# A change to a kernel

A Trainium2 kernel in raw Bass. Each change is traced through the code before it is run; then its result is given, and at the end why.

## The inputs

From the reference program:

~~~python
D_MODEL = 1024
BATCH = 1
SEQ = 512
DEPTH = 4
N_MIXERS = 3
N_NSA = (DEPTH + 2) // 3
N_SGU = (DEPTH + 1) // 3
N_POOL = DEPTH // 3
RMS_EPS = 1e-6
LN_EPS = 1e-5
NEG_INF = -1e30
FORCE_SCORE = 1e9
NSA_HEADS = 16
NSA_KV_GROUPS = 4
NSA_HPG = NSA_HEADS // NSA_KV_GROUPS
NSA_HEAD_DIM = D_MODEL // NSA_HEADS
CMP_BLOCK = 32
CMP_STRIDE = 16
CMP_HIDDEN = 4 * NSA_HEAD_DIM
SEL_BLOCK = 64
SEL_TOPN = 16
WINDOW = 512
NSA_QBLOCK = 64
NSA_IN = NSA_HEADS * NSA_HEAD_DIM + 6 * NSA_KV_GROUPS * NSA_HEAD_DIM + 3 * NSA_HEADS
ROPE_THETA = 500000.0
ROPE_DIM = NSA_HEAD_DIM // 4
SGU_GROUPS = 8
SGU_WIDTH = D_MODEL
SGU_GROUP_DIM = SGU_WIDTH // SGU_GROUPS
SGU_CHUNK = 128
POOL_WINDOWS = (2, 4, 8, 16)
POOL_GROUPS = len(POOL_WINDOWS)
POOL_WIDTH = D_MODEL
POOL_GROUP_DIM = POOL_WIDTH // POOL_GROUPS
FFN_HIDDEN = -(-8 * D_MODEL // (3 * 256)) * 256
kernel_name = 'hybrid_nsa_gmlp_pool_swiglu_trunk'
~~~

The reference program's inputs, by name, type and shape:

~~~text
x: float32 [1, 512, 1024]
positions: int32 [1, 512]
mix_norm: float32 [4, 1024]
ffn_norm: float32 [4, 1024]
final_norm: float32 [1024]
nsa_w_in: float32 [2, 1024, 2608]
nsa_cmp_pos_k: float32 [2, 32, 64]
nsa_cmp_k_w1: float32 [2, 2048, 256]
nsa_cmp_k_w2: float32 [2, 256, 64]
nsa_cmp_pos_v: float32 [2, 32, 64]
nsa_cmp_v_w1: float32 [2, 2048, 256]
nsa_cmp_v_w2: float32 [2, 256, 64]
nsa_w_out: float32 [2, 1024, 1024]
sgu_w_in: float32 [1, 1024, 2048]
sgu_ln_g: float32 [1, 1024]
sgu_ln_b: float32 [1, 1024]
sgu_w_s: float32 [1, 8, 128, 128]
sgu_b_s: float32 [1, 8, 128]
sgu_w_out: float32 [1, 1024, 1024]
pool_w_in: float32 [1, 1024, 1024]
pool_w_grp: float32 [1, 4, 256, 256]
pool_scale: float32 [1, 1024]
pool_w_out: float32 [1, 1024, 1024]
ffn_w_gate_up: float32 [4, 1024, 5632]
ffn_w_down: float32 [4, 2816, 1024]
~~~

## The kernel

This version passes the check below. Parts that the changes do not touch are left out, as marked.

~~~python
from contextlib import ExitStack
import numpy as np
import concourse.bass as bass
from concourse import mybir
F32 = mybir.dt.float32
F32R = mybir.dt.float32r
BF16 = mybir.dt.bfloat16
I32 = mybir.dt.int32
ALU = mybir.AluOpType
ACT = mybir.ActivationFunctionType
AX = mybir.AxisListType
P = 128
S = 512
D = 1024
MT = D // P
TT = S // P
HEADS, GROUPS, DH = 16, 4, 64
NCMP = 32
# ... lines 19 to 21 left out
RING = 4
# ... lines 23 to 26 left out
RMS_EPS, LN_EPS, NEG = 1e-6, 1e-5, -1e30
ROPE_THETA, ROPE_DIM = 500000.0, 16
# ... lines 29 to 31 left out
(KC, VC, KS, KWIN, W1K, W1V, W2, Q, GATE, V, NSA_OUT) = (0, 2, 4, 6, 8, 12, 16, 17, 25, 26, 30)
SGU_V, SGU_WS, SGU_U, SGU_OUT = 0, 8, 9, 17
POOL_Z, POOL_GRP, POOL_OUT = 0, 8, 10
TWO_PI = (6.28125, 0.0019340515136718750, 1.2556659146e-6)
# ... lines 36 to 41 stand in the diff
                  ("invf", 1), ("anyvalid", 1), ("corr", 4 * POOL_PAD)):
    PAR[_name] = _at
    _at += _n
PAR_COLS = _at
CON = {"ident": 0, "swap": 128, "causal": 256, "tril": 384, "cmask": 512, "end": 512 + TT * P}
# ... lines 47 to 61 left out
        self.norms = 2 * len(mixers) + 1
# ... lines 63 to 72 left out
VW = DH + 1
# ... lines 74 to 100 left out
def build(nc, x_in, positions, stream, params, consts, b_s, out, mixers=MIXERS):
    plan = Plan(mixers)
    ctx = ExitStack()
    with ctx:
        home = {}
        def sb(name, shape, dt):
            t = ctx.enter_context(nc.sbuf_tensor(name, shape, dt))
            home[name] = nc.sbuf_base - 4 * int(np.prod(shape[1:]))
            return t
        def over(name, shape, base, at):
            return nc.alloc_sbuf_tensor_at(name, shape, F32, offset=home[base] + 4 * at)
        def sem(name):
            return ctx.enter_context(nc.semaphore(name))
# ... lines 114 to 123 left out
        big = sb("big", [P, 2 * GROUPS * KCW], F32)
        tmp_all = sb("tmp", [P, TT * 2 * GROUPS * VW], F32)
        rstat = sb("rstat", [P, S + 2 * TT], F32)
        vstat = sb("vstat", [P, S + 2 * TT], F32)
        work = sb("work", [P, 2, S], F32)
        work2 = sb("work2", [P, 2, S], F32)
# ... lines 130 to 133 left out
        ident = sb("ident", [P, P], F32)
        tril = sb("tril", [P, P], BF16)
        ones = sb("ones", [P, P], F32R)
# ... lines 137 to 139 left out
        cmask_b = sb("cmask_b", [P, TT, P], BF16)
        kc_hi = sb("kc_hi", [P, P], F32R)
        kc_lo = sb("kc_lo", [P, P], F32R)
        gates = sb("gates", [P, TT, 3, HEADS], F32)
        nmax = sb("nmax", [P, 4, 4], F32)
# ... lines 145 to 150 stand in the diff
        vbd2 = over("vbd2", [P, 4 * VW], "sm_hi", S)
        vbd3 = over("vbd3", [P, 4 * VW], "sm_lo", S)
        bank = [ctx.enter_context(nc.psum_tensor(f"bank{i}", [P, S], F32)) for i in range(4)]
        pair = ctx.enter_context(nc.psum_tensor("bank45", [P, 2, S], F32))
        bank += [pair[:, 0, :], pair[:, 1, :]]
        bank += [ctx.enter_context(nc.psum_tensor(f"bank{i}", [P, S], F32)) for i in (6, 7)]
# ... lines 157 to 170 left out
        sq_hi = sm_hi[:, 0:2, :].rearrange("p a b -> p (a b)")
        sq_lo = sm_lo[:, 0:2, :].rearrange("p a b -> p (a b)")
# ... lines 173 to 176 left out
        bias_t = work[:, :, :].rearrange("p a b -> p (a b)")
# ... lines 178 to 183 stand in the diff
            return t[:, m, :] if type(m) is int else t[:, bass.ds(m, 1), :].rearrange("p o t -> p (o t)")
# ... lines 185 to 188 left out
        raw_full = [sem(f"raw_full{i}") for i in range(RAW)]
        par_full, con_full, pos_full, x_full, bs_full = (sem(n) for n in (
            "par_full", "con_full", "pos_full", "x_full", "bs_full"))
        out_done = sem("out_done")
        w_hi_ready, w_lo_ready = sem("w_hi_ready"), sem("w_lo_ready")
        block_done = sem("block_done")
# ... lines 195 to 203 stand in the diff
            "con_ready", "ones_ready", "rope_step", "rope_sin"))
        tab_ready = sem("tab_ready")
        rq_hi_ready, rq_lo_ready, swapped, rot_b, rotated = (sem(n) for n in (
            "rq_hi_ready", "rq_lo_ready", "swapped", "rot_b", "rotated"))
        kc_rows, key_hi_ready, key_lo_ready = sem("kc_rows"), sem("key_hi_ready"), sem("key_lo_ready")
        kc_pad = sem("kc_pad")
        cm_full, cm_hi_ready, cm_lo_ready = sem("cm_full"), sem("cm_hi_ready"), sem("cm_lo_ready")
        ch_full, ch_hi_ready = sem("ch_full"), sem("ch_hi_ready")
        kcmp_hi, vcmp_full = sem("kcmp_hi"), sem("vcmp_full")
        vbd_zero, vbd_ready, val_ones = sem("vbd_zero"), sem("vbd_ready"), sem("val_ones")
        gate_turned, gate_ready, gate_masked = sem("gate_turned"), sem("gate_ready"), sem("gate_masked")
        q_hi_ready, q_lo_ready = sem("q_hi_ready"), sem("q_lo_ready")
        score_ready, max_ready, cmax_ready, prob_ready = (sem(n) for n in (
            "score_ready", "max_ready", "cmax_ready", "prob_ready"))
        prob_t, pt_act, pt_dve, pv_done = sem("prob_t"), sem("pt_act"), sem("pt_dve"), sem("pv_done")
        den_step, cs_scaled, w_scaled, cs_added, osum_ready = (sem(n) for n in (
# ... lines 220 to 233 left out
        norm_of_mixer = lambda l: 2 * l
# ... lines 235 to 246 left out
        def wait_x(eng, n, m):
            if n == 0:
                eng.wait_ge(x_full, 16)
            else:
                eng.wait_ge(taken, plan.norm_blocks(n) + m + 1)
# ... lines 252 to 269 left out
            sp.wait_ge(out_done, 16 * MT)
# ... lines 271 to 287 stand in the diff
                    gp.wait_ge(kc_rows, 16 * a + 8 * (v + 1))
                    rows = bass.AP(tensor=big, offset=v * GROUPS * KCW + 2 * k0,
                                   ap=[[2 * GROUPS * KCW, P], [2, 4], [KCW, GROUPS], [16, NCMP]])
                    at = PAR["pos"] + 32 * plan.mixers[l][1] + 16 * v + k0
                    bias = bass.AP(tensor=par, offset=at, ap=[[PAR_COLS, P], [1, 4], [0, GROUPS], [0, NCMP]])
# ... lines 293 to 299 stand in the diff
                gp.memset(vbd3[:, :], 0.0).then_inc(vbd_zero, 1)
                gp.wait_ge(cm_lo_ready, 8 * (a + 1))
                gp.memset(vc_f[:, DH:VW], 1.0).then_inc(vbd_zero, 1)
                gp.wait_ge(vbd_zero, 4 * (a + 1))
                gp.wait_ge(vcmp_full, a + 1)
# ... lines 305 to 308 left out
            def attention(l, a):
                for i in range(ITEMS):
                    e = ITEMS * a + i
                    gp.wait_ge(cs_scaled, e + 1)
                    wait_past(gp, osum_t, e)
                    nc.gpsimd.tensor_tensor(osum, branch[:, 0, :], branch[:, 1, :], ALU.add).then_inc(cs_added, 1)
                    gp.wait_ge(w_scaled, e + 1)
                    gp.wait_ge(cs_added, e + 1)
# ... lines 317 to 327 left out
        def _(act):
            def split(b, slot=None):
# ... lines 330 to 332 left out
                act.wait_ge(raw_full[k], 16 * (nth + 1) if nth is not None else (b - k) * 8 + 16)
                if not (type(b) is int and b < RING):
                    act.wait_ge(block_done, b - RING + 1)
                nc.scalar.activation(w_hi[:, slot, :], raw[:, k, :], ACT.Copy).then_inc(w_hi_ready, 1)
            def split_after(b, slot):
                split(b + AHEAD, (slot + AHEAD) % RING)
# ... lines 339 to 350 stand in the diff
                with act.Fori(0, MT // RING) as i:
                    for k in range(RING):
                        split_after(i * RING + (b0 + k), (s0 + k) % RING)
                        xs_high(n, i * RING + k)
            def ffn(l):
                n = norm_of_ffn(l)
                def hidden_tile(t, b, slot, first=False):
# ... lines 358 to 363 stand in the diff
                    act.wait_ge(hid_full, t + 1)
                for p, tiles in enumerate(PARTS):
                    up, down = plan.part_block(l, p)
                    s0 = up % RING
                    t0 = HIDDEN_TILES * l + 8 * p
                    def pair(i):
                        for k in range(2):
                            hidden_tile(i * 2 + (t0 + k), i * 4 + (up + 2 * k), (s0 + 2 * k) % RING,
                                 p == 0 and k == 0 and type(i) is int)
                            nc.scalar.activation(hid_hi[:, bass.ds(i * 2 + k, 1), :], tmp[:, 3:4, :], ACT.Copy
# ... lines 374 to 380 stand in the diff
                        pair(i)
                    s0d = down % RING
                    with act.Fori(0, MT // RING) as i:
# ... lines 384 to 393 left out
            def nsa(l, a):
                B = plan.mix[l]
                n = norm_of_mixer(l)
                def post(j):
# ... lines 398 to 403 left out
                    for half in range(2):
                        g = 2 * (j % 2) + half
                        src = rt[64 * half:64 * half + 64, :]
                        if j < KS:
# ... lines 408 to 410 left out
                            nc.scalar.activation(kc2[0:64, v, g, 0:S], src, ACT.Copy).then_inc(kc_rows, 1)
                            nc.scalar.activation(kc2[64:128, v, g, 0:S - 1], src[:, 1:S], ACT.Copy
                                                 ).then_inc(kc_rows, 1)
                        else:
                            r = (j - KS) // 2
                            for h in (half, 1 - half):
                                nc.scalar.activation(key_hi[64 * h:64 * h + 64, r, g, :], src, ACT.Copy
                                                     ).then_inc(key_hi_ready, 1)
                def cm_high(c):
# ... lines 420 to 431 stand in the diff
                        post(j - 1)
# ... lines 433 to 479 left out
            def attention(l, a):
# ... lines 481 to 488 left out
                def exponents(p):
# ... lines 490 to 493 left out
                    else:
                        w = P * (t_of(i) + 1)
                        wait_past(act, prob_t, p0 + p - 3)
                        for j in range(n):
                            last = nc.scalar.activation(prob[:, p % 4, bass.ts(j, w)], bank[p % 2][:, bass.ts(j, w)],
                                                        ACT.Exp, bias=nmax[:, p % 4, j:j + 1])
                        last.then_inc(prob_ready, 1)
# ... lines 501 to 506 left out
                for s in range(STEPS):
# ... lines 508 to 513 left out
                            queries_high(a, i)
                    for i in items_at(s, LAST_W, OUT_T):
# ... lines 516 to 525 stand in the diff
                        split_after(b, b % RING)
                    if half == 0:
                        act.wait_ge(norm_step, 5 * (n + 1))
                    act.wait_ge(block_done, B + 4 * half + 4)
                    for t in range(TT):
                        src = bank[4 + t] if half else bank[(B + t) % RING]
                        nc.scalar.activation(sgu_v[:, t, bass.ts(half, S)], src[:, :],
                                             ACT.Gelu_apprx_tanh, scale=rcol[:, t, 0:1]).then_inc(v_gelu, 1)
                split_after(B + SGU_WS, (B + SGU_WS) % RING)
                act.wait_ge(ln_var, 1)
                nc.scalar.activation(lstd[:, 1, :], lstd[:, 0, :], ACT.Sqrt).then_inc(ln_std, 1)
                for m in range(MT):
# ... lines 538 to 540 left out
                    act.wait_ge(mix_full, m + 1)
                    nc.scalar.activation(mix_hi[:, m, :], tmp[:, 3, :], ACT.Copy).then_inc(mix_hi_ready, 1)
# ... lines 543 to 554 stand in the diff
                    if n % 4 == 0:
                        b = B + POOL_GRP + n // 4
# ... lines 557 to 569 left out
            nc.scalar.activation(ident[:, :], con[:, CON["ident"]:CON["ident"] + P], ACT.Copy).then_inc(con_ready, 1)
            nc.scalar.activation(tril[:, :], con[:, CON["tril"]:CON["tril"] + P], ACT.Copy).then_inc(con_ready, 1)
            nc.scalar.activation(swap[:, :], con[:, CON["swap"]:CON["swap"] + P], ACT.Copy).then_inc(con_ready, 1)
            nc.scalar.activation(ident_b[:, :], con[:, CON["ident"]:CON["ident"] + P], ACT.Copy
                                 ).then_inc(con_ready, 1)
            nc.scalar.activation(causal_b[:, :], con[:, CON["causal"]:CON["causal"] + P], ACT.Copy
                                 ).then_inc(con_ready, 1)
            nc.scalar.activation(cmask_b[:, :, :].rearrange("p a b -> p (a b)"),
                                 con[:, CON["cmask"]:CON["cmask"] + TT * P], ACT.Copy).then_inc(con_ready, 1)
            act.wait_ge(rope_step, ROPE_STEPS)
            nc.scalar.activation(rope[:, 1, :], tmp[:, 1, :], ACT.Sin).then_inc(rope_sin, 1)
            nc.scalar.activation(rope[:, 0, :], tmp[:, 2, :], ACT.Sin).then_inc(rope_sin, 1)
            a = 0
            for l, (kind, _) in enumerate(plan.mixers):
# ... lines 584 to 586 left out
                elif kind == "sgu":
                    sgu(l)
# ... lines 589 to 596 stand in the diff
                k = slot % RAW
                dve.wait_ge(w_hi_ready, b + 1)
                nc.vector.tensor_tensor(w_lo[:, slot, :], raw[:, k, :], f32(w_hi[:, slot, :]), ALU.subtract
# ... lines 600 to 602 left out
            def xs_low(n, m, at):
                dve.wait_ge(xs_hi_ready, at + 1)
# ... lines 605 to 613 stand in the diff
                nc.vector.tensor_tensor(t, y, y, ALU.mult).then_inc(sem_, 1)
                dve.wait_ge(sem_, base + 2)
                nc.vector.tensor_tensor(t, t, v, ALU.mult).then_inc(sem_, 1)
                dve.wait_ge(sem_, base + 3)
                nc.vector.tensor_scalar(t, t, -0.5, 1.5, ALU.mult, ALU.add).then_inc(sem_, 1)
                dve.wait_ge(sem_, base + 4)
                nc.vector.tensor_tensor(y, y, t, ALU.mult).then_inc(sem_, 1)
# ... lines 621 to 633 stand in the diff
            def out_projection(l):
                n, b0 = norm_of_ffn(l), plan.out_block(l)
                s0 = b0 % RING
                with dve.Fori(0, MT // RING) as i:
# ... lines 638 to 646 left out
            def ffn(l):
                n = norm_of_ffn(l)
                last = n + 1 == plan.norms - 1
                for p, tiles in enumerate(PARTS):
# ... lines 651 to 653 left out
                    def pair(i):
                        for k in range(2):
                            t, b, slot = i * 2 + (t0 + k), i * 4 + (up + 2 * k), (s0 + 2 * k) % RING
# ... lines 657 to 662 stand in the diff
                            split_after(b + 1, (slot + 1) % RING)
                            dve.wait_ge(block_done, b + 2)
                            nc.vector.tensor_tensor(tmp[:, 2, :], bank[(slot + 1) % RING][:, :], rrow, ALU.mult
# ... lines 666 to 673 left out
                            nc.vector.tensor_tensor(hid_lo[:, h, :], tmp[:, 3:4, :], f32(hid_hi[:, h, :]),
# ... lines 675 to 681 stand in the diff
                        pair(i)
                    s0d = down % RING
                    with dve.Fori(0, MT // RING) as i:
# ... lines 685 to 696 left out
            def nsa(l, a):
                B = plan.mix[l]
# ... lines 699 to 712 left out
                def finish(j):
# ... lines 714 to 731 left out
                    if j >= KS:
                        r = (j - KS) // 2
                        dve.wait_ge(rotated, rho + 1)
                        for half in range(2):
                            g = 2 * (j % 2) + half
                            src = rt[64 * half:64 * half + 64, :]
                            dve.wait_ge(key_hi_ready, 16 * a + 4 * (j - 4) + 2 * half + 1)
                            for h in (half, 1 - half):
                                nc.vector.tensor_tensor(key_lo[64 * h:64 * h + 64, r, g, :], src,
                                                        f32(key_hi[64 * half:64 * half + 64, r, g, :]),
                                                        ALU.subtract).then_inc(key_lo_ready, 1)
                def cm(c):
                    v = c // 4
                    dve.wait_ge(cm_full, 8 * a + c + 1)
                    dve.wait_ge(cm_hi_ready, 8 * a + c + 1)
# ... lines 747 to 753 stand in the diff
                    b, slot = B + j, (B + j) % RING
                    split_after(b, slot)
# ... lines 756 to 761 stand in the diff
                        dve.wait_ge(tab_ready, 2 * (a + 1))
# ... lines 763 to 898 left out
            def sgu(l):
                B, n = plan.mix[l], norm_of_mixer(l)
                def mask_weights():
                    b = B + SGU_WS
                    low = tril[:, :].unsqueeze(1).broadcast_to([P, 8, P])
                    dve.wait_ge(w_hi_ready, b + 1)
# ... lines 905 to 911 stand in the diff
                        if half == 0 and j == 2:
                            norm(n)
# ... lines 914 to 917 left out
                    for t in range(TT):
                        dve.wait_ge(v_gelu, 4 * half + t + 1)
                        nc.vector.bn_stats(bnst[:, t, half, :], sgu_v[:, t, bass.ts(half, S)]).then_inc(taken, 1)
# ... lines 921 to 925 left out
                nc.vector.tensor_scalar(lstd[:, 0, :], mv[:, :, 1], LN_EPS, None, ALU.add).then_inc(ln_var, 1)
                dve.wait_ge(ln_std, 1)
                rsqrt_steps(lstd[:, 0, :], lstd[:, 1, :], lstd[:, 2, :], ln_step, TT)
# ... lines 929 to 934 stand in the diff
                    nc.vector.scalar_tensor_tensor(
                        out=bias_t[:, bass.ts(g, P)], in0=bank[4 + g // 4][:, bass.ts(g % 4, P)],
                        scalar=col("ln_b", g), in1=bs_t[:, bass.ts(g, P)], op0=ALU.mult, op1=ALU.add
                    ).then_inc(bias_ready if g < 7 else taken, 1)
                for m in range(MT):
# ... lines 940 to 942 left out
                    nc.vector.tensor_tensor(tmp[:, 0, :], bank[b % RING][:, :], rrow, ALU.mult).then_inc(taken, 1)
                    dve.wait_ge(mixed, m + 1)
                    dve.wait_ge(taken, B + SGU_U)
                    nc.vector.scalar_tensor_tensor(
# ... lines 947 to 949 left out
                        op0=ALU.mult, op1=ALU.add).then_inc(sv_ready, 1)
                    dve.wait_ge(sv_ready, m + 1)
                    dve.wait_ge(u_gelu, m + 1)
                    nc.vector.tensor_tensor(tmp[:, 3, :], tmp[:, 1, :], tmp[:, 2, :], ALU.mult).then_inc(mix_full, 1)
                    dve.wait_ge(mix_full, m + 1)
                    dve.wait_ge(mix_hi_ready, m + 1)
                    nc.vector.tensor_tensor(mix_lo[:, m, :], tmp[:, 3, :], f32(mix_hi[:, m, :]), ALU.subtract
                                            ).then_inc(mix_lo_ready, 1)
                out_projection(l)
            def pool(l):
# ... lines 960 to 966 stand in the diff
                for z in range(MT):
                    b, m = B + z, MT - 1 - z
# ... lines 969 to 974 stand in the diff
                    nc.vector.tensor_tensor(bufs[0][:, POOL_PAD:], bank[b % RING][:, :], rrow, ALU.mult
# ... lines 976 to 988 left out
                    nc.vector.tensor_tensor(head, head, par[:, at:at + POOL_PAD], ALU.mult).then_inc(pool_step, 1)
# ... lines 990 to 1025 left out
            for i in range(3):
                angle_step(6 + i, nc.vector.scalar_tensor_tensor(out=ang, in0=turn, scalar=-TWO_PI[i], in1=ang,
                                                                 op0=ALU.mult, op1=ALU.add))
            angle_step(9, nc.vector.tensor_scalar(tmp[:, 1, :], ang, PI_F, -PI_F, ALU.min, ALU.max))
            angle_step(10, nc.vector.tensor_scalar(turn, ang, float(np.pi / 2), None, ALU.add))
            angle_step(11, nc.vector.tensor_scalar(aux, turn, float(np.pi), -2.0 * float(np.pi), ALU.is_gt,
                                                   ALU.mult))
            angle_step(12, nc.vector.tensor_tensor(turn, turn, aux, ALU.add))
            angle_step(13, nc.vector.tensor_scalar(turn, turn, PI_F, -PI_F, ALU.min, ALU.max))
            dve.wait_ge(con_ready, 6)
            dve.wait_ge(rope_sin, 2)
            a = 0
            for l, (kind, _) in enumerate(plan.mixers):
                if kind == "nsa":
                    nsa(l, a)
                    a += 1
                elif kind == "sgu":
                    sgu(l)
                else:
# ... lines 1045 to 1052 stand in the diff
        @block.tensor
        def _(pe):
            def mm(out_, w, v, start, stop):
                return nc.tensor.matmul(out_, w, v, start=start, stop=stop)
# ... lines 1057 to 1066 left out
            def project(b, slot, nk, mov, ready=None, opened=False, before=None, order=None):
# ... lines 1068 to 1072 left out
                for k in order:
                    if before is not None:
                        before(k)
                    if ready is not None:
                        pe.wait_ge(ready[0], ready[1] + k + 1)
                    last = mm3(bank[slot][:, :], wslot(slot, k * P), mov(k), k == order[0], k == order[-1])
                last.then_inc(block_done, 1)
            xs = lambda k: (xs_hi[:, k, :], xs_lo[:, k, :])
# ... lines 1081 to 1095 stand in the diff
                for k in range(RING):
                    project(b0 + k, (s0 + k) % RING, MT, mix, ready if k == 0 else None,
                            before=before if k == 0 else None, order=order)
                with pe.Fori(1, MT // RING) as i:
                    for k in range(RING):
                        project(i * RING + (b0 + k), (s0 + k) % RING, MT, mix)
            def ffn(l):
                n = norm_of_ffn(l)
                for p, tiles in enumerate(PARTS):
# ... lines 1105 to 1108 left out
                    if p == 0:
                        project(up, s0, MT, xs, (xs_lo_ready, MT * n))
# ... lines 1111 to 1116 stand in the diff
                            project(i * RING + (up + k), (s0 + k) % RING, MT, xs)
                    s0d = down % RING
                    with pe.Fori(0, MT // RING) as i:
# ... lines 1120 to 1122 left out
            def swap_rows(rho):
                pe.wait_ge(rq_lo_ready, rho + 1)
                if not (type(rho) is int and rho == 0):
# ... lines 1126 to 1132 stand in the diff
                    return mm3(bank[banks[t]][:, :], x_t, wslot((b0 + j) % RING, kk * S, S), k == 0, k == 7)
                for j in range(4):
                    pe.wait_ge(w_lo_ready, b0 + j + 1)
                    if j == 0 and ready is not None:
                        pe.wait_ge(xs_lo_ready, ready + 2)
                        for t in range(TT):
                            pe.wait_ge(taken, b0 - RING + t + 1)
                            for kk in range(2):
                                last = part(j, kk, t)
                    else:
                        for kk in range(2):
                            if ready is not None:
                                pe.wait_ge(xs_lo_ready, ready + 2 * j + kk + 1)
# ... lines 1146 to 1153 stand in the diff
                for j in range(W1K):
# ... lines 1155 to 1162 stand in the diff
                for j in range(W1K, W2):
                    b, slot = B + j, (B + j) % RING
                    v, half = (j - W1K) // 4, j % 2
                    open_block(b)
                    dst = bank[slot if not half else (slot - 1) % RING][:, 0:P]
                    for k in range(8):
# ... lines 1169 to 1171 left out
                        last = mm3(dst, wslot(slot, k * P), (cm_hi[:, v, bass.ts(kt, P)], cm_lo[:, v, bass.ts(kt, P)]),
                                   kt == 0, kt == 15)
                    last.then_inc(block_done, 1)
# ... lines 1175 to 1179 left out
                for q in range(2):
                    last = mm3(bank[6][:, 0:DH], (ch_hi[:, 2 + q, :], ch_lo[:, 2 + q, :]),
                               wslot(slot, 2 * P + q * DH, DH), q == 0, q == 1)
                last.then_inc(block_done, 1)
# ... lines 1184 to 1190 left out
                def turn_gates():
                    pe.wait_ge(taken, B + V)
                    for t in range(TT):
                        last = nc.tensor.transpose(bank[(B + V) % RING][:, bass.ts(t, P)],
# ... lines 1195 to 1201 stand in the diff
                pe.wait_ge(gate_ready, TT * (a + 1))
# ... lines 1203 to 1205 left out
                def scores(p):
# ... lines 1207 to 1210 left out
                    if first == 0:
                        pe.wait_ge(q_lo_ready, 2 * (i0 + i + 1))
                        mm(dst[:, 0:P], ident_b[:, :], cmask_b[:, t, :], True, False)
                        for j in range(4):
                            q = q_home[g][:, j, bass.ts(t, P)]
                            mm(dst[:, bass.ts(j, NCMP)], q, kc_hi[:, bass.ts(g, NCMP)], False, False)
                            last = mm(dst[:, bass.ts(j, NCMP)], q, kc_lo[:, bass.ts(g, NCMP)], False, j == 3)
                    else:
                        w = P * (t + 1)
                        for k in range(n):
# ... lines 1221 to 1224 left out
                            last = mm(dst[:, bass.ts(k * (t + 1) + t, P)], ident_b[:, :], causal_b[:, :], False, True)
                    last.then_inc(score_ready, 1)
                def turn(p):
                    pe.wait_ge(prob_ready, p0 + p + 1)
                    wait_copied(pe, a, p - 2)
                    for k in range(pack_width(p) // P):
                        last = nc.tensor.transpose(bank[2 + p % 2][:, bass.ts(k, P)], prob[:, p % 4, bass.ts(k, P)],
                                                   ident[:, :])
                    last.then_inc(prob_t, 1)
                def products(p):
# ... lines 1235 to 1237 left out
                    if first == 0:
# ... lines 1239 to 1242 left out
                        last = mm(bank[4][:, 0:4 * VW], pt[:, p % 4, 0:P], vbd[g], True, True)
                    else:
                        if first == 5:
                            wait_past(pe, w_scaled, i0 + i)
                        for k in range(n):
                            br, j = (first + k - 1) // 4, (first + k - 1) % 4
                            for kb in range(t + 1):
                                last = mm(bank[5 + br][:, bass.ts(j, VW)], pt[:, p % 4, bass.ts(k * (t + 1) + kb, P)],
                                          val[:, kb, g + GROUPS * br, :], kb == 0, kb == t)
                    last.then_inc(pv_done, 1)
                def turn_out(i):
                    pe.wait_ge(osum_ready, i0 + i + 1)
                    wait_past(pe, o_lo_ready, i0 + i)
                    for m in range(2):
                        last = nc.tensor.transpose(bank[7][:, bass.ts(m, P)], osum[:, bass.ts(m, P)], ident[:, :])
# ... lines 1258 to 1273 left out
                        pe.wait_ge(o_lo_ready, i0 + ITEMS)
# ... lines 1275 to 1282 stand in the diff
                    if m < RING:
# ... lines 1284 to 1287 left out
                def mixing(q):
# ... lines 1289 to 1293 left out
                    for t in range(TT):
                        last = mm(bank[6 + q % 2][:, bass.ts(t, P)], sgu_v[:, t, bass.ts(q, P)],
                                  ws[:, bass.ts(q, P)], True, True)
                    last.then_inc(mixed, 1)
# ... lines 1298 to 1300 left out
                for h in range(2):
                    last = mm(bank[4 + h][:, :], f32(ones[:, :]), ws[:, bass.ts(h, S)], True, True)
                last.then_inc(row_sums, 1)
# ... lines 1304 to 1310 left out
            def pool(l):
                B = plan.mix[l]
                n0 = norm_of_mixer(l)
                for z in range(MT):
# ... lines 1315 to 1320 stand in the diff
                    if n % 4 == 0:
# ... lines 1322 to 1324 left out
                    for c in range(2):
                        k = 2 * (m // 2) + c
                        pe.wait_ge(d_lo, MT - k)
                        last = mm3(dst[:, :], wslot(b % RING, (2 * q + c) * P), hid(k), c == 0, c == 1)
                    last.then_inc(grp_done if n % 4 < 3 else block_done, 1)
# ... lines 1330 to 1333 left out
            for l, (kind, _) in enumerate(plan.mixers):
# ... lines 1335 to 1339 left out
                else:
# ... lines 1341 to 1346 stand in the diff
    return _pad(b)
# ... lines 1348 to 1351 left out
def _stream(i, mixers, total):
    out = []
    for l, (kind, j) in enumerate(mixers):
# ... lines 1355 to 1380 left out
        both = np.stack([gate, lin], axis=1)
# ... lines 1382 to 1389 left out
def _params(i):
# ... lines 1391 to 1406 left out
    half = ROPE_DIM // 2
# ... lines 1408 to 1415 left out
def _consts():
# ... lines 1417 to 1419 left out
    half = ROPE_DIM // 2
# ... lines 1421 to 1431 left out
def kernel(mixers=MIXERS, **inputs):
# ... lines 1433 to 1435 left out
    plan = Plan(mixers)
# ... lines 1437 to 1452 left out
~~~

## The check

Each version is built for the chip and then run in the instruction-level simulator with its race detector on. The run must end, and the outputs must be finite and agree with the reference within bounds. A version can fail by a data race, a semaphore race, a deadlock, NaN or inf, wrong values, a read of memory that it has not written, or a refusal by the build. The simulator fills memory that was never written with NaN and refuses most reads of bytes that still belong to an earlier tile. The race detector takes semaphore waits and drains, with what follows from them, as order. Queue order serves between TensorE's matmuls and transposes, except in the row-tile case below; on another engine it does not order a compute instruction's write after an earlier compute instruction's read, whatever the distance. It also counts as data races, when nothing orders them, two engines on one PSUM bank and 32-partition quadrant, reads included; two matmuls from different row tiles of one tiling mode into one bank and quadrant; and two Pool instructions in which different Q7 cores both read or both write the same 16 partitions, the cores being counted from each operand's start partition. A wait on an engine's compute instruction covers its earlier compute instructions. Most reads of SBUF or PSUM bytes last written under another tensor's name are refused, padding included.

## Change 1, to the kernel above

~~~diff
--- before.py
+++ after.py
@@ -36,6 +36,7 @@
 ROUND = 1.5 * 2.0 ** 23
 PI_F = 3.1415925
 ROPE_STEPS = 13
+SQUARES = 2 * MT - 2
 PAR = {}
 _at = 0
 for _name, _n in (("gn", 9 * MT), ("ln_g", MT), ("ln_b", MT), ("pool_scale", MT), ("pos", 2 * 2 * 16),
@@ -145,6 +146,7 @@
         rden = sb("rden", [P, 3, 4], F32)
         bnst = sb("bnst", [P, TT, 2, 6], F32)
         mv = sb("mv", [P, TT, 2], F32)
+        ncols = sb("ncols", [P, 2, 2 * TT], F32)
         lstd = sb("lstd", [P, 4, TT], F32)
         attn = over("attn", [P, MT, S], "xs_lo", 0)
         branch = over("branch", [P, 4, 4 * DH], "xs_hi", 4 * S)
@@ -178,6 +180,8 @@
         bs_t = work2[:, :, :].rearrange("p a b -> p (a b)")
         con = big[:, 0:CON_COLS]
         rrow, rcol = rstat[:, 0:S], rstat[:, S:S + 2 * TT].rearrange("p (t c) -> p t c", c=2)
+        rstd, vcol, ncol = rstat[:, S:S + 2 * TT], ncols[:, 0, :], ncols[:, 1, :]
+        diag = vstat[:, 0:S].rearrange("p (t q) -> p t q", t=TT)
         def f32(ap):
             return ap.bitcast(F32)
         def tile(t, m):
@@ -195,9 +199,9 @@
         taken = sem("taken")
         xs_hi_ready, xs_lo_ready = sem("xs_hi_ready"), sem("xs_lo_ready")
         sq_step = sem("sq_step")
-        sq_hi_ready, sq_lo_ready = sem("sq_hi_ready"), sem("sq_lo_ready")
         norm_sum, var_ready, std_ready, norm_step = (sem(n) for n in (
             "norm_sum", "var_ready", "std_ready", "norm_step"))
+        diag_ready, row_sum, row_ready = sem("diag_ready"), sem("row_sum"), sem("row_ready")
         silu_ready, hid_full = sem("silu_ready"), sem("hid_full")
         hid_hi_ready, hid_lo_ready = sem("hid_hi_ready"), sem("hid_lo_ready")
         con_ready, ones_ready, rope_step, rope_sin = (sem(n) for n in (
@@ -271,17 +275,20 @@
         @block.gpsimd
         def _(gp):
             def squares(n):
-                base = (2 * MT - 1) * n
+                base = SQUARES * n
                 wait_x(gp, n, 0)
                 if n:
-                    gp.wait_ge(norm_step, 5 * n)
+                    gp.wait_ge(norm_sum, n)
                 gp.tensor_tensor(work[:, 0, :], x[:, 0, :], x[:, 0, :], ALU.mult).then_inc(sq_step, 1)
-                with gp.Fori(1, MT) as m:
+                with gp.Fori(1, MT - 1) as m:
                     wait_x(gp, n, m)
                     gp.wait_ge(sq_step, 2 * m + base - 1)
                     gp.tensor_tensor(work2[:, 0, :], tile(x, m), tile(x, m), ALU.mult).then_inc(sq_step, 1)
                     gp.wait_ge(sq_step, 2 * m + base)
                     gp.tensor_tensor(work[:, 0, :], work[:, 0, :], work2[:, 0, :], ALU.add).then_inc(sq_step, 1)
+                wait_x(gp, n, MT - 1)
+                gp.wait_ge(sq_step, base + SQUARES - 1)
+                gp.tensor_tensor(work2[:, 0, :], x[:, MT - 1, :], x[:, MT - 1, :], ALU.mult).then_inc(sq_step, 1)
             def nsa(l, a):
                 for c in range(8):
                     v, k0 = c // 4, 4 * (c % 4)
@@ -293,7 +300,7 @@
                     wait_past(gp, cm_lo_ready, 8 * a + c)
                     nc.gpsimd.tensor_tensor(tmp[:, 3, :].rearrange("p (k g n) -> p k g n", k=4, g=GROUPS), rows,
                                             bias, ALU.add).then_inc(cm_full, 1)
-                gp.wait_ge(norm_step, 5 * (norm_of_mixer(l) + 1))
+                gp.wait_ge(row_sum, norm_of_mixer(l) + 1)
                 gp.memset(vstat[:, :], 0.0).then_inc(vbd_zero, 1)
                 gp.wait_ge(block_done, plan.mix[l] + W2 + 1)
                 gp.memset(vbd2[:, :], 0.0).then_inc(vbd_zero, 1)
@@ -339,12 +346,12 @@
             def xs_high(n, m):
                 wait_x(act, n, m)
                 nc.scalar.activation(tile(xs_hi, m), tile(x, m), ACT.Copy, scale=g_of(n, m)).then_inc(xs_hi_ready, 1)
-            def sum_split(n):
-                act.wait_ge(sq_step, (2 * MT - 1) * (n + 1))
-                nc.scalar.activation(sq_hi, work[:, 0, :], ACT.Copy).then_inc(sq_hi_ready, 1)
             def root(n):
-                act.wait_ge(var_ready, 2 * (n + 1))
-                nc.scalar.activation(rstat[:, :], vstat[:, :], ACT.Sqrt).then_inc(std_ready, 1)
+                act.wait_ge(var_ready, n + 1)
+                nc.scalar.activation(rstd, vcol, ACT.Sqrt).then_inc(std_ready, 1)
+            def row(n):
+                act.wait_ge(row_sum, n + 1)
+                nc.scalar.activation(rrow, bank[4][:, :], ACT.Copy).then_inc(row_ready, 1)
             def out_projection(l):
                 n, b0 = norm_of_ffn(l), plan.out_block(l)
                 s0 = b0 % RING
@@ -358,6 +365,7 @@
                     split_after(b, slot)
                     if first:
                         root(n)
+                        row(n)
                     act.wait_ge(taken, b + 1)
                     nc.scalar.activation(tmp[:, 1, :], tmp[:, 0, :], ACT.Silu).then_inc(silu_ready, 1)
                     split_after(b + 1, (slot + 1) % RING)
@@ -374,7 +382,6 @@
                                                  ).then_inc(hid_hi_ready, 1)
                     first = 0
                     if p == 0:
-                        sum_split(n)
                         pair(0)
                         first = 1
                     with act.Fori(first, tiles // 2) as i:
@@ -420,12 +427,12 @@
                     act.wait_ge(cm_full, 8 * a + c + 1)
                     nc.scalar.activation(cm_hi[:, c // 4, bass.ts(c % 4, S)], tmp[:, 3, :], ACT.Copy
                                          ).then_inc(cm_hi_ready, 1)
-                sum_split(n)
                 for j in range(W1K):
                     b, slot = B + j, (B + j) % RING
                     split_after(b, slot)
                     if j == 0:
                         root(n)
+                        row(n)
                     if j not in (VC, VC + 1):
                         rope_high(b, slot, 14 * a + (j if j < 2 else j - 2))
                     if j:
@@ -516,10 +523,11 @@
                         out_high(i)
             def sgu(l):
                 B, n = plan.mix[l], norm_of_mixer(l)
-                sum_split(n)
                 for half in range(2):
                     for j in range(4):
                         b = B + 4 * half + j
+                        if half == 0 and j == 3:
+                            row(n)
                         if half == 0 and j == 2:
                             root(n)
                             act.dma_start(bs_t, b_s.partition_broadcast(P)).then_inc(bs_full, 16)
@@ -543,12 +551,12 @@
                 out_projection(l)
             def pool(l):
                 B = plan.mix[l]
-                sum_split(norm_of_mixer(l))
                 for z in range(MT):
                     m = MT - 1 - z
                     split_after(B + z, (B + z) % RING)
                     if z == 0:
                         root(norm_of_mixer(l))
+                        row(norm_of_mixer(l))
                     act.wait_ge(d_full, z + 1)
                     nc.scalar.activation(hid_hi[:, m, :], tmp[:, 3, :], ACT.Copy).then_inc(d_hi, 1)
                 for n in range(MT):
@@ -589,8 +597,8 @@
                 else:
                     pool(l)
                 ffn(l)
-            sum_split(plan.norms - 1)
             root(plan.norms - 1)
+            row(plan.norms - 1)
         @block.vector
         def _(dve):
             def split(b, slot):
@@ -605,9 +613,6 @@
                 nc.vector.scalar_tensor_tensor(out=tile(xs_lo, m), in0=tile(x, m), scalar=g_of(n, m),
                                                in1=f32(tile(xs_hi, m)), op0=ALU.mult, op1=ALU.subtract
                                                ).then_inc(xs_lo_ready, 1)
-            def sum_split(n):
-                dve.wait_ge(sq_hi_ready, n + 1)
-                nc.vector.tensor_tensor(sq_lo, work[:, 0, :], f32(sq_hi), ALU.subtract).then_inc(sq_lo_ready, 1)
             def rsqrt_steps(v, y, t, sem_, base):
                 nc.vector.reciprocal(y, y).then_inc(sem_, 1)
                 dve.wait_ge(sem_, base + 1)
@@ -621,13 +626,12 @@
                 dve.wait_ge(sem_, base + 5)
             def norm(n):
                 dve.wait_ge(norm_sum, n + 1)
-                nc.vector.tensor_scalar(vstat[:, 0:S], bank[4][:, :], 1.0 / D, RMS_EPS, ALU.mult, ALU.add
+                nc.vector.tensor_scalar(vcol, bank[5][:, 0:2 * TT], 1.0 / D, RMS_EPS, ALU.mult, ALU.add
                                         ).then_inc(var_ready, 1)
-                nc.vector.tensor_scalar(vstat[:, S:S + 2 * TT], bank[5][:, 0:2 * TT], 1.0 / D, RMS_EPS, ALU.mult,
-                                        ALU.add).then_inc(var_ready, 1)
                 dve.wait_ge(std_ready, n + 1)
-                both = work[:, :, :].rearrange("p a b -> p (a b)")[:, 0:S + 2 * TT]
-                rsqrt_steps(vstat[:, :], rstat[:, :], both, norm_step, 5 * n)
+                rsqrt_steps(vcol, rstd, ncol, norm_step, 5 * n)
+                nc.vector.tensor_tensor(diag, ident[:, :].unsqueeze(1).broadcast_to([P, TT, P]),
+                                        rcol[:, :, 0:1].broadcast_to([P, TT, P]), ALU.mult).then_inc(diag_ready, 1)
             def add_residual(m, b, slot):
                 dve.wait_ge(block_done, b + 1)
                 nc.vector.tensor_tensor(tile(x, m), bank[slot][:, :], tile(x, m), ALU.add).then_inc(taken, 1)
@@ -657,6 +661,7 @@
                             split_after(b, slot)
                             if p == 0 and k == 0 and type(i) is int:
                                 norm(n)
+                                dve.wait_ge(row_ready, n + 1)
                             dve.wait_ge(block_done, b + 1)
                             nc.vector.tensor_tensor(tmp[:, 0, :], bank[slot][:, :], rrow, ALU.mult
                                                     ).then_inc(taken, 1)
@@ -675,7 +680,6 @@
                                                     ALU.subtract).then_inc(hid_lo_ready, 1)
                     first = 0
                     if p == 0:
-                        sum_split(n)
                         pair(0)
                         first = 1
                     with dve.Fori(first, tiles // 2) as i:
@@ -747,7 +751,6 @@
                     nc.vector.tensor_tensor(cm_lo[:, v, bass.ts(c % 4, S)], tmp[:, 3, :],
                                             f32(cm_hi[:, v, bass.ts(c % 4, S)]), ALU.subtract
                                             ).then_inc(cm_lo_ready, 1)
-                sum_split(n)
                 for v in range(2):
                     nc.vector.memset(kc2[:, v, :, S - 1:KCW], 0.0).then_inc(kc_pad, 1)
                 for j in range(W1K):
@@ -756,6 +759,7 @@
                     if j == 0:
                         norm(n)
                         dve.wait_ge(rope_sin, 2)
+                        dve.wait_ge(row_ready, n + 1)
                         for i in range(2):
                             nc.vector.tensor_tensor(work[:, i, :], rope[:, i, :], rrow, ALU.mult
                                                     ).then_inc(tab_ready, 1)
@@ -905,7 +909,6 @@
                     nc.vector.tensor_tensor(ws[:, :].rearrange("p (g t) -> p g t", g=8),
                                             raw[:, b % RAW, :].rearrange("p (g t) -> p g t", g=8), low, ALU.mult
                                             ).then_inc(w_lo_ready, 1)
-                sum_split(n)
                 for half in range(2):
                     for j in range(4):
                         b = B + 4 * half + j
@@ -929,6 +932,7 @@
                 for t in range(TT):
                     nc.vector.tensor_scalar(sgu_v[:, t, :], sgu_v[:, t, :], mv[:, t, 0:1], lstd[:, 1, t:t + 1],
                                             ALU.subtract, ALU.mult).then_inc(vn_ready, 1)
+                dve.wait_ge(row_ready, n + 1)
                 dve.wait_ge(row_sums, 1)
                 dve.wait_ge(bs_full, 16)
                 for g in range(8):
@@ -960,7 +964,6 @@
                 B = plan.mix[l]
                 width = POOL_PAD + S
                 bufs = [big[:, i * width:(i + 1) * width] for i in range(3)]
-                sum_split(norm_of_mixer(l))
                 for buf in bufs:
                     nc.vector.memset(buf[:, 0:POOL_PAD], 0.0).then_inc(z_pad, 1)
                 steps = 0
@@ -969,6 +972,7 @@
                     split_after(b, b % RING)
                     if z == 0:
                         norm(norm_of_mixer(l))
+                        dve.wait_ge(row_ready, norm_of_mixer(l) + 1)
                         dve.wait_ge(z_pad, 3)
                     gi = m // 2
                     dve.wait_ge(block_done, b + 1)
@@ -1045,8 +1049,8 @@
                     pool(l)
                 ffn(l)
             n = plan.norms - 1
-            sum_split(n)
             norm(n)
+            dve.wait_ge(row_ready, n + 1)
             for m in range(MT):
                 nc.vector.scalar_tensor_tensor(out=qf[:, m, :], in0=x[:, m, :], scalar=g_of(n, m), in1=rrow,
                                                op0=ALU.mult, op1=ALU.mult).then_inc(y_out, 1)
@@ -1081,15 +1085,18 @@
             hid = lambda k: (hid_hi[:, k, :], hid_lo[:, k, :])
             mix = lambda k: (mix_hi[:, k, :], mix_lo[:, k, :])
             def norm(n):
-                pe.wait_ge(sq_lo_ready, n + 1)
+                pe.wait_ge(sq_step, SQUARES * (n + 1))
                 if n == 0:
                     pe.wait_ge(ones_ready, 1)
-                mm(bank[4][:, :], ones[:, :], sq_hi, True, False)
-                mm(bank[4][:, :], ones[:, :], sq_lo, False, True)
                 for t in range(TT):
-                    mm(bank[5][:, 2 * t:2 * t + 2], sq_hi[:, bass.ts(t, P)], ones[:, 0:2], True, False)
-                    last = mm(bank[5][:, 2 * t:2 * t + 2], sq_lo[:, bass.ts(t, P)], ones[:, 0:2], False, True)
+                    for sq in (work, work2):
+                        last = mm(bank[5][:, 2 * t:2 * t + 2], sq[:, 0, bass.ts(t, P)], f32(ones[:, 0:2]),
+                                  sq is work, sq is work2)
                 last.then_inc(norm_sum, 1)
+            def norm_row(n):
+                pe.wait_ge(diag_ready, n + 1)
+                mm(bank[4][:, :], f32(ones[:, :]), diag.rearrange("p t q -> p (t q)"), True, True
+                   ).then_inc(row_sum, 1)
             def out_projection(l, ready=None, before=None, order=range(MT)):
                 b0 = plan.out_block(l)
                 s0 = b0 % RING
@@ -1111,6 +1118,8 @@
                         norm(n)
                         for k in range(1, RING):
                             project(up + k, (s0 + k) % RING, MT, xs)
+                            if k == 1:
+                                norm_row(n)
                         first = 1
                     with pe.Fori(first, tiles // 2) as i:
                         for k in range(RING):
@@ -1126,7 +1135,7 @@
                     pe.wait_ge(rot_b, rho)
                 mm(bank[5][:, :], swap[:, :], sq_hi, True, False)
                 mm(bank[5][:, :], swap[:, :], sq_lo, False, True).then_inc(swapped, 1)
-            def values(b0, banks, amid=None, ready=None, spare=0):
+            def values(b0, banks, amid={}, ready=None, spare=0):
                 def part(j, kk, t):
                     k = 2 * j + kk
                     x_t = (xs_hi[:, k, bass.ts(t, P)], xs_lo[:, k, bass.ts(t, P)])
@@ -1146,8 +1155,8 @@
                             for t in range(TT):
                                 last = part(j, kk, t)
                     last.then_inc(block_done, 1 + spare * (j == 3))
-                    if j == 1 and amid is not None:
-                        amid()
+                    if j in amid:
+                        amid[j]()
             def nsa(l, a):
                 B = plan.mix[l]
                 n = norm_of_mixer(l)
@@ -1155,8 +1164,8 @@
                     project(B + j, (B + j) % RING, MT, xs, (xs_lo_ready, MT * n) if j == 0 else None)
                     if j == 0:
                         norm(n)
-                        if a == 0:
-                            pe.wait_ge(con_ready, 6)
+                    if j == 1:
+                        norm_row(n)
                     if j and j - 1 not in (VC, VC + 1):
                         swap_rows(14 * a + (j - 1 if j - 1 < 2 else j - 3))
                 swap_rows(14 * a + 5)
@@ -1195,7 +1204,7 @@
                                                    work2[:, 0, bass.ts(t, P)], ident[:, :])
                     last.then_inc(gate_turned, 1)
                 pe.wait_ge(rot_b, 14 * (a + 1))
-                values(B + V, range(4, 8), turn_gates)
+                values(B + V, range(4, 8), {1: turn_gates})
                 out_projection(l, before=attention(l, a))
             def attention(l, a):
                 p0, i0 = NPACKS * a, ITEMS * a
@@ -1275,8 +1284,9 @@
                 return last_out
             def sgu(l):
                 B, n = plan.mix[l], norm_of_mixer(l)
-                values(B, [(B + t) % RING for t in range(TT)], lambda: norm(n), MT * n)
-                pe.wait_ge(var_ready, 2 * (n + 1))
+                values(B, [(B + t) % RING for t in range(TT)], {1: lambda: norm(n), 2: lambda: norm_row(n)}, MT * n)
+                pe.wait_ge(var_ready, n + 1)
+                pe.wait_ge(row_ready, n + 1)
                 values(B + 4, range(4, 8), spare=1)
                 def unit(m):
                     b = B + SGU_U + m
@@ -1315,6 +1325,8 @@
                     project(B + z, (B + z) % RING, MT, xs, (xs_lo_ready, MT * n0) if z == 0 else None)
                     if z == 0:
                         norm(n0)
+                    if z == 1:
+                        norm_row(n0)
                 for n in range(MT):
                     m, dst = grouped(l, n)
                     b, q = B + POOL_GRP + n // 4, m % 4
@@ -1341,6 +1353,7 @@
                     pool(l)
                 ffn(l)
             norm(plan.norms - 1)
+            norm_row(plan.norms - 1)
 def _tiles(w, nk=MT):
     K, M = w.shape
     b = w.reshape(K // P, P, M // P, P).transpose(2, 1, 0, 3).reshape(M // P, P, (K // P) * P)
~~~

### Trace

1. The hunks in order.
- `SQUARES = 2 * MT - 2` = 14.
- New SBUF tensor `ncols` [P,2,8] F32, 64 bytes per partition.
- Views `rstd`, `vcol`, `ncol`, and `diag` over `vstat[:, 0:S]`.
- Semaphores: `sq_hi_ready` and `sq_lo_ready` go; `diag_ready`, `row_sum` and `row_ready` come.
- Pool `squares`: the last add goes, tile 7's square stays in `work2`, and the reuse wait becomes `norm_sum, n`.
- Pool `nsa`: the `vstat` memset waits on `row_sum`.
- ScalarE: `sum_split` goes, `root` covers 8 columns, and `row` copies bank 4 to `rrow`; calls in ffn, nsa, sgu, pool and at the end.
- VectorE: `sum_split` goes, `norm` works on columns and builds `diag`, and `row_ready` waits are added.
- TensorE: `norm` uses bank 5 only; `norm_row` writes bank 4; `values` takes a dict `amid`; the `con_ready` wait in nsa goes.

2. Pool counts. One first square, then `gp.Fori(1, MT - 1)` gives m=1..6 with two increments each, then one more: 1+12+1 = 14.
At m=1 the waits are base+1 and base+2, leaving base+3. At m=4 they are base+7 and base+8. At m=6 they are base+11 and base+12, leaving base+13.
The last square waits `base + SQUARES - 1` = base+13, so the add that read `work2` has ended. TensorE waits `SQUARES * (n + 1)`, and base is `SQUARES * n`. The counts agree.

3. Does Pool overwrite `work` or `work2` while TensorE still reads them? `squares(n)` waits `gp.wait_ge(norm_sum, n)`, and norm n-1 raises `norm_sum` to n on its last matmul. Those reads are over.
Other users of the two buffers in the previous layer (rope tables, gates, `bias_t`, `bs_t`) lie before the residual that `wait_x(gp, n, 0)` waits for through `taken`. The weaker wait suffices.

4. The squares now stay live until the bank 5 matmuls end, longer than before. Who could write them first?
In nsa, VectorE writes `work[:, i, :]` after `norm(n)`, which waits `norm_sum`. In sgu the `bs_t` DMA into `work2` follows `root(n)`, which waits `var_ready, n + 1`, raised by VectorE after its `norm_sum` wait. `bias_t` comes later still. No printed writer gets in early.

5. The arithmetic of bank 5. For each t, `work` starts with start=True and `work2` follows with start=False, stop=True. The Trainium skill's PSUM page says a first matmul clears bits over the whole bank, not data. Each pair closes before the next starts, so columns 2t and 2t+1 hold work+work2 summed over partitions.
Seven squares are in `work` and the eighth in `work2`: all 1024 features. The operands are both fp32, `ones` through `f32`, and `ones_ready` is waited on at n=0.

6. The VectorE chain. `vcol` takes all 8 columns of bank 5, one PSUM input. `root` reads `vcol` after `var_ready, n + 1` and writes `rstd`; `rsqrt_steps` starts after `std_ready` and makes five increments, with the last wait at base+5.
`diag` then reads `rcol[:, :, 0:1]`, the same bytes as `rstd`, so the read follows a completed write. `ident` was written by ScalarE, and VectorE waits `con_ready, 6` before the layers. `ncol` is written before it is read; `vcol` is rewritten only after the earlier `std_ready` and norm waits.
Shapes: both inputs broadcast to [128,4,128], matching `diag`.

7. `norm_row`: out[m, t*128+q] = sum over p of ident[p,q]*rstd[p,t], which is rstd[q,t], the scale of token 128t+q. That is `rrow`'s layout, 512 fp32 columns in one bank. The values match the former row.

8. Who owns `vstat`? TensorE reads `diag` before `row_sum`, and Pool's memset now waits `row_sum, norm_of_mixer(l) + 1`. The later `diag` write by norm n+1 follows `norm_sum`, a TensorE instruction after attention's reads. The former tail `vstat[:, S:]` has no reader in the new norm.

9. `rrow` reuse: `row` waits `row_sum`, which follows `diag_ready`, which follows earlier VectorE reads of `rrow`. The new readers wait on `row_ready` in ffn, nsa, pool and the final scale; in sgu the wait precedes the biases and the `u` loop that uses `rrow`. Gelu needs only `rcol` and waits `norm_step`.

10. Banks 4 and 5. In sgu, TensorE waits `var_ready, n + 1` and `row_ready, n + 1` before `values(B + 4, range(4, 8), spare=1)`: VectorE's read of bank 5 and ScalarE's of bank 4 are finished.
In nsa, `swap_rows` writes bank 5 after `norm_row` has waited `diag_ready`, past the bank 5 read. Bank 4 is next written in `values(B + V, ...)`, behind `rot_b`, which VectorE raises after `row_ready`. In pool the grouped products wait `d_lo`, which lies behind `norm` and `row_ready`.

11. The removed `pe.wait_ge(con_ready, 6)`: is `swap` safe? At j=1 the order is `norm_row(n)` then `swap_rows`. `diag_ready` comes from VectorE after its own wait for `con_ready` 6, so all six ScalarE copies are ordered before the first use of `swap`.

12. Does the added round trip deadlock? In nsa, ScalarE at j=0 runs `split_after`, `root`, `row`; `row` needs TensorE's block B+1 and then `diag`. VectorE also splits before `norm`. `AHEAD` is in an omitted line; for any lead of at least one block, B+1's weights are split before either engine stops. Bank B+1 depends on older takes, not on the new row. Pool and ffn have the same order, with z=1 and k=1.
In sgu, ScalarE does `root` at j=2 and `row` at j=3, while TensorE does `norm` after j=1 and `norm_row` after j=2. Block j=2 needs weights split by then, and VectorE's norm is at j=2, so `row_sum` can rise before ScalarE's j=3 split is needed. At the end, `root`/`row`, `norm` and `norm`/`norm_row` pair up. No cycle shows.

13. Waits lost with `sum_split`. `sq_hi` and `sq_lo` now serve only rope: ScalarE's write follows `root`, hence earlier VectorE reads, and VectorE's follows `norm_sum`, hence earlier TensorE reads. The `kc2` pad memset lies in `big`: before the first nsa `con_ready, 6` covers the constants' readers, and before later ones the preceding ffn's waits do.
Semaphores grow by one net and SBUF by 64 bytes; totals cannot be formed from the printed lines. The `amid={}` default is never mutated, and both callers that use it pass dicts.

14. Forecast: no fault is found. The riskiest new access is TensorE's late read of `work`/`work2`, closed by `gp.wait_ge(norm_sum, n)` and the `norm_sum` wait in `norm`; next is the row round trip, whose exact lead is in an omitted line. The version should pass.

Verdict before the run: it passes the check (chance of passing: 84 in 100).

### Result

The version passed the check. It also gave the right result on a Trainium2 chip.

## Why change 1 passed

A near version failed with a data race:

~~~text
RaceCondition: Single-core race (core 0)
WRITE(big) without proper synchronization with prior op READ(big) which is Activation instruction #13, but this WRITE is only synchronized with Activation instructions through #11.
Prior Instruction I-705 : ACT Activation out=[dt.bfloat16@tril_set:[[128, 128], [1, 128]]] in=[dt.float32@big_set+384:[[4224, 128], [1, 128]], 0, 1, 0] func=ActivationFunctionType.Copy  update:S[con_ready]++1
Current Instruction I-4616 : DVE Memset wait:S[rope_step]>=13 out=[dt.float32@big_set+511:[[4224, 128], [528, 4], [1, 17]]] mode=Const constant=0  update:S[kc_pad]++1
~~~

From that version to this one:

~~~diff
--- before.py
+++ after.py
@@ -631,6 +631,4 @@
                 dve.wait_ge(std_ready, n + 1)
                 rsqrt_steps(vcol, rstd, ncol, norm_step, 5 * n)
-                if n == 0:
-                    dve.wait_ge(con_ready, 6)
                 nc.vector.tensor_tensor(diag, ident[:, :].unsqueeze(1).broadcast_to([P, TT, P]),
                                         rcol[:, :, 0:1].broadcast_to([P, TT, P]), ALU.mult).then_inc(diag_ready, 1)
@@ -1039,4 +1037,6 @@
             angle_step(12, nc.vector.tensor_tensor(turn, turn, aux, ALU.add))
             angle_step(13, nc.vector.tensor_scalar(turn, turn, PI_F, -PI_F, ALU.min, ALU.max))
+            dve.wait_ge(con_ready, 6)
+            dve.wait_ge(rope_sin, 2)
             a = 0
             for l, (kind, _) in enumerate(plan.mixers):
~~~

The weak place is the `kc2` pad memset in VectorE's `nsa`. `kc2` lies in `big`, whose first columns are `con`. The change deletes `sum_split(n)` just before that memset, and with it a `sq_hi_ready` wait on ScalarE, an engine that queues its six constant copies before the layers. `norm(n)` cannot replace it, since it comes later, at j=0.

What still orders the memset is `dve.wait_ge(con_ready, 6)`, run once before the layer loop, and the `dve.wait_ge(rope_sin, 2)` after it, which would also do alone, since ScalarE issues its two `Sin` activations after the six copies. The near version lacks both there: it has the `con_ready` wait inside `norm`, under `if n == 0:`. This protects `diag`'s read of `ident` but comes too late for the memset.

Its message shows this. I-705, Activation instruction #13, reads `big_set+384` for 128 columns, 384 to 511. I-4616 starts at 511, so they share column 511. The memset was ordered only through Activation #11; its printed wait, `S[rope_step]>=13`, says nothing of ScalarE's copies.

The rule is the check's: waits and drains, with what follows from them, give order across engines. The former kernel had both covers; this version keeps the early one. The same `con_ready` wait, through `diag_ready`, also replaces TensorE's deleted `con_ready` wait before `swap`.

The trace in hindsight. The forecast was right. Step 13 decided it: it saw that the pad memset lies in `big` and closed it with `con_ready, 6`. Steps 6 and 11 used the same wait for `ident` and `swap`. Step 14 ranked the reads of `work` and `work2` as riskiest and did not name this memset. 

Step 12 rested on the left-out `AHEAD`, step 10 on left-out `rot_b` increments, and step 8 on left-out attention lines. The pass settles the first-order doubts: no deadlock, no reported race, and the outputs within bounds, in the simulator. The separate chip run gave the right result.

To carry over. When a change deletes a block containing a cross-engine wait, find which later writes to shared bytes relied on it, and check that each remaining wait comes before those writes rather than merely in the same layer.
